# A change to a kernel

A Trainium2 kernel in raw Bass. Each change is traced through the code before it is run; then its result is given, and at the end why.

## The inputs

From the reference program:

~~~python
D_MODEL = 1024
BATCH = 1
SEQ = 256
DEPTH = 1
POOL_WIDTH = D_MODEL // 2
POOL_GROUPS = 4
POOL_GROUP_DIM = POOL_WIDTH // POOL_GROUPS
POOL_WINDOWS = (2, 4, 8, 16)
N_HEADS = 8
HEAD_DIM = 64
ATTN_WIDTH = N_HEADS * HEAD_DIM
ROT_DIM = HEAD_DIM // 4
ROPE_THETA = 500000.0
IDX_HEADS = 8
IDX_DIM = 64
TOPK_MAX = 256
Q_BLOCK = 128
N_BRANCH = 2
D_FF = 2816
CONV_WIDTH = 3
EPS = 1e-6
IN_SPLITS = (POOL_WIDTH, ATTN_WIDTH, ATTN_WIDTH, ATTN_WIDTH,
             IDX_HEADS * IDX_DIM, IDX_DIM, IDX_HEADS, N_BRANCH * D_MODEL)
D_IN = POOL_WIDTH + 3 * ATTN_WIDTH + IDX_HEADS * IDX_DIM + IDX_DIM + IDX_HEADS + N_BRANCH * D_MODEL
DEPTH_2 = 2
CTX_LEN = 256
GRID_W = 64
N_HEADS_2 = D_MODEL // HEAD_DIM
CONV_CH = D_MODEL // 2
FOURIER_CH = D_MODEL // 2
FOURIER_GROUP = 64
WIN_ROWS = 8
WIN_COLS = 16
D_FF_2 = 4 * D_MODEL
N_MOD = 6
_drawn_inputs = setup_inputs
def setup_inputs(seed=0):
    out = dict(first_inputs(seed))
    for name, value in second_inputs(seed + 1).items():
        if name != "x":
            out[name + "_2"] = value
    return out
def setup_inputs(seed=0):
    import zlib
    import numpy as np
    out = dict(_drawn_inputs(seed))
    spreads = {}
    factors = {'conv_b': 3.897,
     'norm_mix_g_2': 5.655,
     'norm_mlp_g_2': 37.856,
     'na_q_g_2': 200.0,
     'na_k_g_2': 200.0,
     'na_rpb_2': 200.0,
     'ctx_2': 8.0,
     'c_ctx_2': 8.0,
     'na_w_qkv_2': 8.0,
     'na_w_out_2': 8.0}
    for name, (base, spread) in spreads.items():
        noise = np.random.default_rng([zlib.crc32(name.encode()), seed]).standard_normal(out[name].shape)
        drawn = base * np.exp(spread * noise) if base else spread * noise
        out[name] = __import__('jax').numpy.asarray(drawn.astype(out[name].dtype))
    for name, factor in factors.items():
        out[name] = (out[name] * factor).astype(out[name].dtype)
    return out
~~~

## The kernel

This version passes the check below. Parts that the changes do not touch are left out, as marked.

~~~python
import numpy as np
import concourse.bass as bass
from concourse import mybir
P = 128
D = 1024
EPS = 1e-6
BIG = -3.0e38
GONE = -3.4e38
DFF1 = 2816
IN_CHUNKS = 38
WEIGHTS = {
    "w_in": (8, IN_CHUNKS), "pool_w": (1, 4), "w_pool": (4, 8), "w_attn": (4, 8), "w_out": (8, 8),
# ... lines 13 to 16 left out
PARAMS = {}
CONSTS = {}
SEQS = {}
def _columns(table, spec):
    at = 0
# ... lines 22 to 57 left out
NRAW, NHI = 9, 4
def weight_plan():
    plan, n = [], 0
    for name in ORDER:
# ... lines 62 to 64 left out
        kt, nt = WEIGHTS[name]
# ... lines 66 to 79 left out
SPLIT = [i for i, (name, _) in enumerate(PLAN) if name != "ada"]
SPLIT_AT = {PLAN[i]: s for s, i in enumerate(SPLIT)}
def walk(name):
    kt, nt = WEIGHTS[name]
    for blk in range(kt * nt):
# ... lines 85 to 88 left out
        if blk % 8 == 7 or blk == kt * nt - 1:
            yield "after", blk // 8
            i = UNIT[name, blk // 8] + 1
            while (name in ADA_AFTER or name in MOD_AFTER) and PLAN[i][0] == "ada" and i not in before(next_stage(name)):
                yield "ada", i
# ... lines 94 to 98 left out
def split_places():
    hi, lo, n_hi, n_lo = {}, {}, 1, 1
    for i, (name, _) in enumerate(PLAN):
        later = [s for s, at in enumerate(SPLIT) if at >= i][:3 if name == "ada" else 4]
        upto = min(later[-1] + 1 if later else len(SPLIT), sum(at < i + NRAW for at in SPLIT))
        hi[i] = range(n_hi, max(n_hi, upto))
        n_hi = max(n_hi, upto)
        ahead = max(n_hi - 1, sum(at <= i for at in SPLIT))
        lo[i] = range(n_lo, max(n_lo, ahead))
        n_lo = max(n_lo, ahead)
    return hi, lo
def mm_counts():
    unit_done, chunk_done, n = {}, {}, 0
    for i, (name, u) in enumerate(PLAN):
        if name == "ada":
# ... lines 114 to 116 left out
            continue
        kt, nt = WEIGHTS[name]
        for blk in range(8 * u, min(8 * u + 8, kt * nt)):
            chunk_end, unit_end = blk % kt == kt - 1, blk % 8 == 7 or blk == kt * nt - 1
            n += chunk_end or unit_end
            if chunk_end:
                chunk_done[name, blk // kt] = n
# ... lines 124 to 129 left out
CHUNK_AT = {key: g for g, key in enumerate(CHUNKS)}
def end_of(name):
    return CHUNK_DONE[name, WEIGHTS[name][1] - 1]
IN_TURN = {
    "residual": [("wout_r", 8), ("down_r", 8), ("xout", 8), ("about_r", 16), ("d0a_r", 16), ("d0b_r", 16), ("nao_r", 8),
                 ("d1_r", 8)],
# ... lines 136 to 151 left out
    "hidden_hi": [("H_hi", 22), ("h0a_hi", 16), ("h0b_hi", 16), ("h1_hi", 32)],
    "hidden_lo": [("H_lo", 22), ("h0a_lo", 16), ("h0b_lo", 16), ("h1_lo", 32)],
    "rescaled": [("resc_w_in", 38), ("resc_w_up", 44), ("resc_w1_1", 32)],
    "input_hi": [("O_hi", 4), ("B_hi", 4), ("mix_hi", 4), ("Z_hi", 8), ("C_hi", 4), ("D_hi", 4), ("O2_hi", 8)],
    "input_lo_v": [("O_lo", 4), ("mix_lo", 4)],
    "input_lo": [("B_lo", 4), ("Z_lo", 8), ("C_lo", 4), ("D_lo", 4), ("O2_lo", 8)],
# ... lines 158 to 161 left out
    def wait_ge(self, signal, n):
        n += signal.base
        if n > self.met.get(signal.stem, 0):
            self.eng.wait_ge(signal.sem, n)
            self.met[signal.stem] = n
class Signal:
    def __init__(self, stem, sem, base=0):
        self.stem, self.sem, self.base, self.n = stem, sem, base, 0
    def up(self):
        self.n += 1
        return 1
class Signals:
    def __init__(self, nc):
        self.nc, self.made = nc, {}
        for stem, turns in IN_TURN.items():
            sem, base = nc.alloc_semaphore("s_" + stem), 0
# ... lines 178 to 180 left out
    def __call__(self, name):
        if name not in self.made:
            self.made[name] = Signal(name, self.nc.alloc_semaphore("s_" + name))
# ... lines 184 to 191 left out
def launch_program(nc, dram, out):
# ... lines 193 to 196 left out
    MUL, ADD, SUB, MAXOP, MINOP = ALU.mult, ALU.add, ALU.subtract, ALU.max, ALU.min
    S = Signals(nc)
    base = (nc.sbuf_base + 63) // 64 * 64
    here = [base]
    def sb(name, cols, dt=f32, at=None, parts=P):
        if at is None:
            at = here[0]
            here[0] += -(-cols * 4 // 64) * 64
        return nc.alloc_sbuf_tensor_at(name, [parts, cols], dt, offset=at)[:, :]
    raw = [sb(f"raw{i}", 1024) for i in range(NRAW)]
    wlo = [sb(f"wlo{i}", 1024, f32r, at=base + 4096 * i) for i in range(NRAW)]
    whi = [sb(f"whi{i}", 1024, f32r) for i in range(NHI)]
    R = sb("R", 8 * 512).rearrange("p (c t) -> p c t", c=8)
    Ahi = sb("Ahi", 8 * 512, f32r).rearrange("p (c t) -> p c t", c=8)
# ... lines 211 to 216 stand in the diff
    con = sb("con", N_CONSTS)
    seqs = sb("seqs", N_SEQS, at=h_at + 65536 - 4 * N_SEQS)
    ada = sb("ada", 2 * 96).rearrange("p (l v c) -> p l v c", l=2, v=2)
    G = sb("G", 2 * 2 * 2 * 8).rearrange("p (l w v c) -> p l w v c", l=2, w=2, v=2)
    GF = sb("GF", 8)
    shift_out = sb("shift_out", 2)
    column = sb("column", 8)
    cond = sb("cond", 8 * 32).rearrange("p (k m) -> p k m", k=8)
    pick = sb("pick", 2 * 32).rearrange("p (v m) -> p v m", v=2)
    small = sb("small", 64)
    sq = [sb(f"sq{i}", 512) for i in range(2)]
    tmp = [sb(f"tmp{i}", 512) for i in range(6)]
    ssum = sb("ssum", 512)
    modsum = [[sb(f"modsum{pair}{v}", 1024, at=here[0] + 4096 * (2 * v + pair)) for v in range(2)] for pair in range(2)]
    X = [sb(f"X{i}", 512) for i in range(2)]
    Y = [sb(f"Y{i}", 512) for i in range(4)]
    rst = sb("rst", 512)
    ssum_g = sb("ssum_g", 256)
    ssum_c = sb("ssum_c", 256)
    if here[0] > nc.sbuf_usable_end:
        raise ValueError(f"SBUF: {here[0]} of {nc.sbuf_usable_end}")
    ps = [nc.alloc_psum_tensor(f"ps{i}", [P, 512], f32)[:, :] for i in range(8)]
    def param(name, i=0, n=1):
        at, _ = PARAMS[name]
        return par[:, at + i:at + i + n]
    def const(name, i=0, n=None):
        at, m = CONSTS[name]
        n = m if n is None else n
        return con[:, at + i:at + i + n]
    def seq_const(name, i=0, n=None):
        at, m = SEQS[name]
        n = m if n is None else n
        return seqs[:, at + i:at + i + n]
    ident = const("ident")
    LEFT, RIGHT, WHOLE = slice(0, 256), slice(256, 512), slice(0, 512)
    def plain(ap):
        return ap.bitcast(f32)
    def h32(name, cols, at):
        return sb(name, cols, at=h_at + at)
# ... lines 256 to 261 left out
    vT = h32("vT", 1024, 14336).rearrange("p (c t) -> p c t", c=4)
    vtok = h32("vtok", 1024, 18432).rearrange("p (t c) -> p t c", t=2)
    sig = h32("sig", 4096, 22528).rearrange("p (c t) -> p c t", c=16)
    upad = h32("upad", 4 * 272, 38912).rearrange("p (c t) -> p c t", c=4)
    ptmp = h32("ptmp", 2 * 272, 38912 + 4352).rearrange("p (c t) -> p c t", c=2)
    pooled = h32("pooled", 1024, 38912 + 6528).rearrange("p (c t) -> p c t", c=4)
    score = h32("score", 2 * 256, 49664).rearrange("p (b t) -> p b t", b=2)
    mask = h32("mask", 384, 52736)
# ... lines 270 to 275 stand in the diff
    AX_ = h32("AX", 2048, 8192).rearrange("p (c t) -> p c t", c=4)
    Zc = h32("Zc", 2048, 16384).rearrange("p (c t) -> p c t", c=4)
    YT = h32("YT", 4096, 24576).rearrange("p (t c m) -> p t c m", t=4, c=4)
    cv = h32("cv", 2048, 40960).rearrange("p (c t) -> p c t", c=4)
    k2 = [h32(f"k2_{i}", 512, 2048 * i) for i in range(3)]
    q2 = [h32(f"q2_{i}", 256, 6144 + 1024 * i) for i in range(3)]
    v2 = [h32(f"v2_{i}", 512, 9216 + 2048 * i).rearrange("p (t c) -> p t c", t=4) for i in range(3)]
    o2 = [h32(f"o2_{i}", 256, 15360 + 1024 * i) for i in range(2)]
    bt = [h32(f"bt{i}", 512, at).rearrange("p (b t) -> p b t", b=2) for i, at in enumerate((17408, 19456, 21504, 49152))]
    pts = [h32(f"pt{i}", 1024, 23552 + 4096 * i) for i in range(2)]
    Ohi = Hlo[:, 0:2048].rearrange("p (c t) -> p c t", c=8)
    Olo = Hlo[:, 2048:4096].rearrange("p (c t) -> p c t", c=8)
    Ehi, Elo = [x.rearrange("p c t -> p (c t)")[:, :8 * 258].rearrange("p (c t) -> p c t", c=8) for x in (Ahi, Alo)]
    E_hi, E_lo = Ahi[:, :, RIGHT], Alo[:, :, RIGHT]
    def Hc(c, T):
        return Hhi[:, c * T:(c + 1) * T], Hlo[:, c * T:(c + 1) * T]
# ... lines 292 to 299 left out
    def z_parts(c):
        return (Ahi[:, c, LEFT], Alo[:, c, LEFT]) if c < 4 else (Zhi[:, c - 4], Zlo[:, c - 4])
    def softmax_columns(h):
        at = 8 + 8 * (h % 4)
        return [small[:, at + 2 * i:at + 2 * i + 2] for i in range(3)]
# ... lines 305 to 308 left out
    values_after = {u: p for p, u in enumerate(product_after)}
# ... lines 310 to 325 left out
    def sync_program(e):
        w = Waits(e)
        def load(i):
            name, u = PLAN[i]
            cols = dram[name].shape[2]
            if i >= NRAW and PLAN[i - NRAW][0] == "ada" and PLAN[i - NRAW][1] in MOD:
                w.wait_ge(S("mod"), PLAN[i - NRAW][1] - MOD.start + 1)
            elif i >= NRAW:
                w.wait_ge(S("mm"), UNIT_DONE[i - NRAW])
# ... lines 335 to 340 left out
        def load_bias(h):
            w.wait_ge(S("mm"), end_of("w2_0b"))
# ... lines 343 to 345 left out
        for h in range(2):
            e.dma_start(R[:, 4 * h:4 * h + 4, 0:256], dram["x"][:, 4 * h:4 * h + 4]).then_inc(S(f"x{h}").sem, 16)
# ... lines 348 to 351 left out
        for i in range(NRAW, len(PLAN)):
            if i == 24:
                e.dma_start(R[:, :, 256:512], dram["ctx"]).then_inc(S("ctx").sem, 16)
# ... lines 355 to 357 left out
            at = i - (NRAW - 1)
            if at == UNIT["na_in", 0] - 1:
                for h in range(4):
                    load_bias(h)
            if at > 0 and PLAN[at][0] == "na_in":
                _, scores, _ = attend2(PLAN[at][1])
                if scores and scores[1] == 1 and scores[0] < 6:
                    for x in range(2):
                        load_bias(2 * scores[0] + 4 + x)
        for c in range(8):
            w.wait_ge(S("d1_r"), c + 1)
            e.dma_start(out[:, c], R[:, c, LEFT]).then_inc(S("out").sem, 16)
        w.wait_ge(S("out"), 128)
# ... lines 371 to 377 stand in the diff
                g = CHUNK_AT[name, n]
                o = ps[g % 3][:, :Tn]
                if g >= 3:
                    signal, count = bank_left(*CHUNKS[g - 3])
                    w.wait_ge(S(signal), count)
                for k in range(kt):
                    blk = n * kt + k
                    s = SPLIT_AT[name, blk // 8]
                    c = blk % 8 * 128
                    w_hi = whi[s % NHI][:, c:c + 128]
                    w_lo = wlo[SPLIT[s] % NRAW][:, c:c + 128]
                    ah, al = acts(k)
                    ah, al = ah[:, :Tn], al[:, :Tn]
                    last = k == kt - 1
# ... lines 392 to 397 stand in the diff
                        e.matmul(o, w_lo, ah, start=False, stop=False)
# ... lines 399 to 406 stand in the diff
                        e.matmul(o, w_hi, al, start=False, stop=False)
                        low_ready(s)
                        m = e.matmul(o, w_lo, ah, start=False, stop=last)
                        if last or end:
                            m.then_inc(S("mm").sem, 1)
                    if last and during:
                        during(n)
                    if midway and k == kt // 2 - 1:
                        midway(n)
                    if end and following:
                        following(blk // 8)
        def low_ready(s):
            w.wait_ge(S("wlo"), s + 1)
        def ready(signal, per=1, base=0):
            def wait(k):
                w.wait_ge(S(signal), base + per * (k + 1))
            return wait
# ... lines 424 to 433 left out
        def ada_unit(i):
            iu = UNIT["ada", i]
# ... lines 436 to 445 left out
            m.then_inc(S("mm").sem, 1)
# ... lines 447 to 462 left out
        def ada_following(name, u):
            i = UNIT[name, u] + 1
            while PLAN[i][0] == "ada" and i not in before(next_stage(name)):
                ada_unit(PLAN[i][1])
                i += 1
# ... lines 468 to 481 left out
        def row_sum(bank, total, last, part_signal, part, square_signal, square, done):
# ... lines 483 to 485 left out
            e.matmul(bank, const("ones"), last, start=False, stop=True).then_inc(S(done).sem, 1)
# ... lines 487 to 498 left out
        def first_chunk():
            o = ps[0][:, :256]
            w.wait_ge(S("whi"), 1)
            def high(ks):
                for k in ks:
                    w.wait_ge(S("e0_hi"), k + 1)
                    e.matmul(o, whi[0][:, 128 * k:128 * k + 128], E_hi[:, k], start=k == 0, stop=False)
            def low(ks):
                for k in ks:
                    w.wait_ge(S("e0_lo"), k + 1)
                    m = e.matmul(o, whi[0][:, 128 * k:128 * k + 128], E_lo[:, k], start=False, stop=k == 7)
                return m
            def weight_low(ks):
                low_ready(0)
# ... lines 513 to 519 left out
            low(range(4, 8)).then_inc(S("mm").sem, 1)
# ... lines 521 to 594 left out
        def after_in(u):
# ... lines 596 to 603 left out
            ada_following("w_in", u)
        first_chunk()
        linear("w_in", 256, lambda k: (E_hi[:, k], E_lo[:, k]), ready("e0_hi"), ready("e0_lo"), during=during_in,
               following=after_in, begin=1)
        s = SPLIT_AT["pool_w", 0]
        w_hi, w_lo = whi[s % NHI], wlo[SPLIT[s] % NRAW]
        for n in range(4):
            g = CHUNK_AT["pool_w", n]
            o = ps[g % 3][:, :256]
            signal, count = bank_left(*CHUNKS[g - 3])
            w.wait_ge(S(signal), count)
            w.wait_ge(S("whi"), s + 1)
            w.wait_ge(S("B_hi"), n + 1)
            e.matmul(o, w_hi[:, 128 * n:128 * n + 128], Ahi[:, 4 + n, LEFT], start=True, stop=False)
            w.wait_ge(S("B_lo"), n + 1)
            e.matmul(o, w_hi[:, 128 * n:128 * n + 128], Alo[:, 4 + n, LEFT], start=False, stop=False)
            low_ready(s)
# ... lines 621 to 627 stand in the diff
            written("w_up", n)
        linear("w_up", 256, lambda k: (E_hi[:, k], E_lo[:, k]), ready("e1_hi"), ready("e1_lo"), during=during_up,
               following=lambda u: ada_following("w_up", u))
# ... lines 631 to 637 stand in the diff
        def during_ab(n):
            c = n - 1
            if 0 <= c < 4:
                w.wait_ge(S("ab"), c + 1)
                w.wait_ge(S("seqs"), 16)
                for t4 in range(4):
                    f = 4 * c + t4
                    if f >= 2:
# ... lines 646 to 659 left out
        linear("ab_in", 512, lambda k: (Ahi[:, k], Alo[:, k]), n2_hi, n2_lo, during=during_ab)
        w.wait_ge(S("ab_yt"), 16)
        for c in range(4):
# ... lines 663 to 665 left out
            for q in range(2):
                for n, (tile, part, tab) in enumerate(((0, 0, "c_seq"), (0, 128, "s_seq"), (1, 0, "c_seq"), (1, 128, "s_seq"))):
# ... lines 668 to 674 left out
        linear("ab_out", 512, lambda k: (Ahi[:, k], Alo[:, k]), C_hi, C_lo)
# ... lines 676 to 682 left out
        linear("w1_0a", 512, lambda k: (Ahi[:, k], Alo[:, k]), ready("m0_hi", 2), ready_low("m0_lo", "m0_lp", 2),
               during=lambda n: mod_summed("w1_0a", n))
        linear("w2_0a", 512, lambda k: Hc(k, 512), ready("h0a_hi"), ready("h0a_lo"), during=lambda n: written("w2_0a", n))
        linear("w1_0b", 512, lambda k: (Ahi[:, k], Alo[:, k]), ready("m0_hi", 2), ready_low("m0_lo", "m0_lp", 2),
               during=lambda n: mod_summed("w1_0b", n))
        linear("w2_0b", 512, lambda k: Hc(k, 512), ready("h0b_hi"), ready("h0b_lo"), during=lambda n: written("w2_0b", n))
# ... lines 689 to 703 left out
        def head_sum(j, src, T, n):
            w.wait_ge(S("na"), n + 1)
            o = turn_bank("norm", j)[:, :T]
# ... lines 707 to 738 left out
        def during_na(n):
            m = n - 1
            if 0 <= m < 24:
                if norm2(m):
                    j, _, T = norm2(m)
                    head_sum(j, sq[j % 2][:, :T], T, m)
# ... lines 745 to 761 left out
        linear("na_in", lambda n: 256 if NA_CHUNKS[n][0] == "q" else 512, lambda k: (Ahi[:, k], Alo[:, k]), ready("na_hi", 2),
               ready_low("na_lo", "na_lp", 2), during=during_na, midway=lambda n: after_na(n - 1))
        def out_part(n, pairs):
# ... lines 765 to 768 left out
            w.wait_ge(S("whi"), s + 1)
            low_ready(s)
            for k in pairs:
                w_hi = whi[s % NHI][:, 128 * k:128 * k + 128]
                w_lo = wlo[SPLIT[s] % NRAW][:, 128 * k:128 * k + 128]
                w.wait_ge(S("O2_hi"), k + 1)
                e.matmul(o, w_hi, Ohi[:, k], start=k == 0, stop=False)
                e.matmul(o, w_lo, Ohi[:, k], start=False, stop=False)
                w.wait_ge(S("O2_lo"), k + 1)
                m = e.matmul(o, w_hi, Olo[:, k], start=False, stop=k == 7)
                if k == 7:
                    m.then_inc(S("mm").sem, 1)
# ... lines 781 to 791 left out
        linear("na_out", 256, lambda k: (Ohi[:, k], Olo[:, k]), ready("O2_hi"), ready("O2_lo"), begin=3)
        def during_1(n):
            if n == 0:
                row_sum(ps[4][:, :256], ssum[:, :256], sq[1][:, :256], "m1_part", 6, "m1_sq", 8, "m1_sum")
        def e2_hi(k):
            w.wait_ge(S("e2_shift"), 2)
            w.wait_ge(S("e2_hi"), k + 1)
        def e2_lo(k):
# ... lines 800 to 806 stand in the diff
            i = SPLIT[s]
            cols = dram[PLAN[i][0]].shape[2]
            w.wait_ge(S(f"load{i % NRAW}"), 16 * (i // NRAW + 1))
            if s >= NHI:
                w.wait_ge(S("mm"), UNIT_DONE[SPLIT[s - NHI]])
            e.activation(whi[s % NHI][:, :cols], raw[i % NRAW][:, :cols], ACT.Copy).then_inc(S("whi").sem, 1)
        def his(i):
            for s in HI_AT[i]:
                hi(s)
        def product(name, n):
            w.wait_ge(S("mm"), CHUNK_DONE[name, n])
            return ps[CHUNK_AT[name, n] % 3]
        def early_hi(st, into, c, cols, gain):
            e.activation(into[:, c, :cols.stop - cols.start], R[:, c, cols], ACT.Copy, scale=gain).then_inc(S(st + "_hi").sem, 1)
# ... lines 821 to 826 left out
        def shifted_hi(st, c, x, cols, layer, which, count):
            for i, q in enumerate(range(cols.start // 256, cols.stop // 256)):
                w.wait_ge(S(st + "_t"), count + i + 1)
                e.activation(Ahi[:, c, half(q)], x[:, half(i)], ACT.Identity,
                             bias=ada[:, layer, q, 24 * which + c:24 * which + c + 1]).then_inc(S(st + "_hi").sem, 1)
# ... lines 832 to 838 left out
        hi(0)
# ... lines 840 to 862 left out
        def out1_hi(p):
            w.wait_ge(S("pv"), p + 1)
            e.activation(Ahi[:, p, LEFT], ps[3][:, 0:256], ACT.Copy).then_inc(S("O_hi").sem, 1)
        def pooled_hi(g):
            w.wait_ge(S("pooled"), g + 1)
            e.activation(Ahi[:, 4 + g, LEFT], pooled[:, g], ACT.Copy).then_inc(S("B_hi").sem, 1)
        for what, i in walk("w_in"):
# ... lines 870 to 877 left out
            if what == "ada":
# ... lines 879 to 903 left out
        for what, i in walk("pool_w"):
            if what == "unit":
                his(UNIT["pool_w", 0])
            if what == "chunk":
                e.activation(Ahi[:, 4 + i, LEFT], product("pool_w", i)[:, :256], ACT.Copy,
                             scale=param("pool_scale", i)).then_inc(S("mix_hi").sem, 1)
        def merged_hi(c):
            w.wait_ge(S("z2"), c + 1)
            w.wait_ge(S("mm"), end_of("w_attn"))
            e.activation(z_parts(c)[0], z2[:, c], ACT.Copy).then_inc(S("Z_hi").sem, 1)
# ... lines 914 to 922 left out
        def after_out(c):
            w.wait_ge(S("wout_r"), c + 1)
# ... lines 925 to 947 left out
        def up_hi(m):
            c = m // 2
            w.wait_ge(S("up_ab"), c + 1)
            e.activation(Hc(c, 256)[0], tmp[m % 4][:, :256], ACT.Copy).then_inc(S("H_hi").sem, 1)
        def up_finish(m):
            silu(m) if m % 2 == 0 else up_hi(m)
        for what, i in walk("w_up"):
# ... lines 955 to 958 left out
            if what == "chunk":
# ... lines 960 to 966 left out
                if n >= 4:
                    w.wait_ge(S("up_ab"), n // 2 - 1)
                    w.wait_ge(S("H_lo"), n // 2 - 1)
# ... lines 970 to 974 left out
        def square_down(c):
            w.wait_ge(S("down_r"), c + 1)
# ... lines 977 to 982 left out
        def context_step(u):
# ... lines 984 to 990 left out
            if 7 <= u <= 14:
                c = u - 7
                w.wait_ge(S("nc_t"), c + 1)
                e.activation(Ahi[:, c, RIGHT], nc_x[c % 5][:, :256], ACT.Identity,
                             bias=ada[:, 0, 1, c:c + 1]).then_inc(S("nc_hi").sem, 1)
# ... lines 996 to 1009 left out
        for c in range(8):
            w.wait_ge(S("n2_t"), c + 1)
            e.activation(Ahi[:, c, LEFT], tmp[c % 5][:, :256], ACT.Identity, bias=ada[:, 0, 0, c:c + 1]).then_inc(S("n2_hi").sem, 1)
# ... lines 1013 to 1017 left out
        for what, i in walk("ab_in"):
            if what == "unit":
                his(UNIT["ab_in", i])
            if what == "chunk":
                c = i % 4
                if i < 8:
                    e.activation((F if i < 4 else AX_)[:, c], product("ab_in", i), ACT.Copy).then_inc(S("ab").sem, 1)
# ... lines 1025 to 1029 left out
        w.wait_ge(S("mm"), end_of("ab_in"))
        for c in range(4):
            w.wait_ge(S("ab_v"), c + 5)
            e.activation(Ahi[:, c], cv[:, c], ACT.Copy).then_inc(S("C_hi").sem, 1)
        for c in range(4):
            w.wait_ge(S("D_x"), c + 1)
            e.activation(Ahi[:, 4 + c], tmp[c], ACT.Copy).then_inc(S("D_hi").sem, 1)
# ... lines 1037 to 1063 left out
        def hidden_hi(st, n, T):
            w.wait_ge(S(st + "_sq"), n + 1)
            e.activation(Hc(n, T)[0], tmp[n % 5][:, :T], ACT.Copy).then_inc(S(st + "_hi").sem, 1)
        for x in "ab":
# ... lines 1068 to 1070 left out
            for what, i in walk(name):
# ... lines 1072 to 1075 left out
                if what == "chunk":
                    if i:
                        if x == "b" and i == 1:
                            w.wait_ge(S("mm"), end_of("w2_0a"))
# ... lines 1080 to 1101 left out
        w.wait_ge(S("mm"), end_of("w2_0b"))
# ... lines 1103 to 1141 left out
        for what, i in walk("na_in"):
            if what == "unit":
                his(UNIT["na_in", i])
            if what == "chunk":
                n = i
                c = NA_CHUNKS[n][1]
                if norm2(n - 1):
                    j, _, T = norm2(n - 1)
                    head_root(j, T)
                o = product("na_in", n)
                if norm2(n):
                    j, dst, T = norm2(n)
# ... lines 1154 to 1156 left out
                    e.activation(dst, o[:, :T], ACT.Copy).then_inc(S("na_copy").sem, 1)
                    if c:
                        w.wait_ge(S("hn_sum"), j - 1)
                    e.activation(sqr[:, :T], o[:, :T], ACT.Square).then_inc(S("na").sem, 1)
# ... lines 1161 to 1169 left out
        w.wait_ge(S("mm"), end_of("na_in"))
        w.wait_ge(S("pv2"), 8)
        for x in (256, 257):
            e.activation(Ehi[:, :, x], ada[:, 1, 0, 24:32], ACT.Copy).then_inc(S("e2_shift").sem, 1)
# ... lines 1174 to 1191 left out
        for what, i in walk("w1_1"):
            if what == "unit":
                his(UNIT["w1_1", i])
            if what == "chunk":
# ... lines 1196 to 1202 left out
                if n >= 5:
                    w.wait_ge(S("h1_lo"), n - 4)
# ... lines 1205 to 1209 left out
    def vector_program(e):
        w = Waits(e)
        own = S("v_step")
        def lo(s):
            i = SPLIT[s]
            cols = dram[PLAN[i][0]].shape[2]
            w.wait_ge(S("whi"), s + 1)
# ... lines 1217 to 1221 left out
        def product(name, n):
            w.wait_ge(S("mm"), CHUNK_DONE[name, n])
            return ps[CHUNK_AT[name, n] % 3]
        def early_lo(st, hi, into, c, cols, gain):
            w.wait_ge(S(st + "_hi"), c + 1)
            e.scalar_tensor_tensor(into[:, c, :256], R[:, c, cols], gain, plain(hi[:, c, :256]), MUL, SUB).then_inc(S(st + "_lo").sem, 1)
        def mean_inverse(st, r, total):
            w.wait_ge(S(st + "_sum"), 1)
            e.tensor_scalar(r, total, 1.0 / D, EPS, MUL, ADD).then_inc(own.sem, own.up())
# ... lines 1231 to 1237 left out
        def ada_copied(quad):
            if quad < 3:
                w.wait_ge(S("mm"), UNIT_DONE[UNIT["ada", 16 * quad + 15]])
# ... lines 1241 to 1316 left out
        def index_sum(job):
# ... lines 1318 to 1320 left out
            for x in range(2):
# ... lines 1322 to 1328 left out
                else:
                    w.wait_ge(S("idx_acc"), j)
                    e.scalar_tensor_tensor(acc, r, weight, acc, MUL, ADD).then_inc(S("idx_acc").sem, 1)
        masked = set()
        def index_largest(b, rounds):
# ... lines 1334 to 1336 left out
            if b not in masked:
# ... lines 1338 to 1340 left out
                e.tensor_tensor(score[:, b, diag], score[:, b, diag], const("causal"), ADD).then_inc(own.sem, own.up())
            for _ in range(rounds):
                w.wait_ge(own, own.n)
                e.max(small[:, 0:8], acc).then_inc(own.sem, own.up())
                w.wait_ge(own, own.n)
                e.match_replace(acc, small[:, 0:8], acc, GONE).then_inc(own.sem, own.up())
        def index_mask(b):
            diag = slice(256 * b, 256 * b + 128)
            w.wait_ge(own, own.n)
            e.tensor_scalar(mask[:, BLOCK[b]], score[:, b, :128 * (b + 1)], GONE, BIG, ALU.not_equal, MUL).then_inc(own.sem, own.up())
            w.wait_ge(own, own.n)
            e.tensor_tensor(mask[:, diag], mask[:, diag], const("causal"), MINOP).then_inc(S("mask").sem, 1)
        def scores1(p):
            for x in range(2):
# ... lines 1355 to 1360 left out
                e.scalar_tensor_tensor(X[x][:, 0:384], ps[4 + x][:, 0:384], 0.125, mask, MUL, ADD).then_inc(S("sc_x").sem, 1)
# ... lines 1362 to 1371 left out
        def out1_lo(p):
            w.wait_ge(S("O_hi"), p + 1)
            e.tensor_tensor(Alo[:, p, LEFT], ps[3][:, 0:256], plain(Ahi[:, p, LEFT]), SUB).then_inc(S("O_lo").sem, 1)
        for what, i in walk("w_in"):
# ... lines 1376 to 1404 left out
            if what == "ada":
                ada_place(i)
        los(UNIT["pool_w", 0])
        for i in range(4):
            o = product("pool_w", i)[:, :256]
            w.wait_ge(S("mix_hi"), i + 1)
            e.scalar_tensor_tensor(Alo[:, 4 + i, LEFT], o, param("pool_scale", i), plain(Ahi[:, 4 + i, LEFT]),
                                   MUL, SUB).then_inc(S("mix_lo").sem, 1)
        w.wait_ge(S("sig"), 16)
        for what, i in walk("w_attn"):
            if what == "unit":
                los(UNIT["w_attn", i])
            if what == "chunk":
                o = product("w_attn", i)[:, :256]
                e.scalar_tensor_tensor(branch[:, i], sig[:, 8 + i], 1.0, o, ADD, MUL).then_inc(S("ya").sem, 1)
        for what, i in walk("w_pool"):
            if what == "unit":
                los(UNIT["w_pool", i])
            if what == "chunk":
                o = product("w_pool", i)[:, :256]
                w.wait_ge(S("B_lo"), 4)
                e.scalar_tensor_tensor(z2[:, i], sig[:, i], 1.0, o, ADD, MUL).then_inc(S("yp").sem, 1)
                w.wait_ge(S("yp"), i + 1)
                w.wait_ge(S("ya"), i + 1)
                e.tensor_tensor(z2[:, i], z2[:, i], branch[:, i], ADD).then_inc(S("z2").sem, 1)
        for what, i in walk("w_out"):
            if what == "unit":
                los(UNIT["w_out", i])
# ... lines 1433 to 1440 stand in the diff
            if what == "ada":
                ada_place(i)
        def up_taps(n):
            o, x = Y[n % 4][:, :256], tmp[n % 4][:, :256]
            ch = n // 2 + 22 * (n % 2)
            w.wait_ge(S("resc_w_up"), n + 1)
            w.wait_ge(S("up_x"), n + 1)
            e.scalar_tensor_tensor(x[:, 1:256], o[:, 0:255], param("conv_w", 44 + ch), x[:, 1:256], MUL, ADD).then_inc(own.sem, own.up())
            w.wait_ge(own, own.n)
            e.scalar_tensor_tensor(x[:, 2:256], o[:, 0:254], param("conv_w", ch), x[:, 2:256], MUL, ADD).then_inc(S("up_conv").sem, 1)
        for what, i in walk("w_up"):
# ... lines 1452 to 1462 left out
            if what == "ada":
# ... lines 1464 to 1468 left out
        def context_lo(c):
            w.wait_ge(S("nc_hi"), c + 1)
            w.wait_ge(S("nc_t"), c + 1)
            e.scalar_tensor_tensor(Alo[:, c, RIGHT], nc_x[c % 5][:, :256], ada[:, 0, 1, c:c + 1], plain(Ahi[:, c, RIGHT]),
                                   ADD, SUB).then_inc(S("nc_lo").sem, 1)
        def context_step(u):
            if u == 6:
                mean_inverse("nc", rst[:, RIGHT], ps[4][:, :256])
            if 7 <= u <= 14:
# ... lines 1478 to 1481 left out
                e.scalar_tensor_tensor(nc_x[c % 5][:, :256], R[:, c, RIGHT], G[:, 0, 0, 1, c:c + 1], rst[:, RIGHT],
                                       MUL, MUL).then_inc(S("nc_t").sem, 1)
                if c >= 4:
                    context_lo(c - 4)
            if u == 15:
                for c in range(4, 8):
                    context_lo(c)
        for what, i in walk("w_down"):
# ... lines 1490 to 1497 stand in the diff
        w.wait_ge(S("nx_sum"), 1)
        e.tensor_scalar(small_m, ps[5][:, :256], EPS / D, EPS * EPS, MUL, ADD).then_inc(own.sem, own.up())
        w.wait_ge(own, own.n)
        w.wait_ge(S("ng_sum"), 1)
        e.scalar_tensor_tensor(r12, ps[4][:, :256], 1.0 / D, small_m, MUL, ADD).then_inc(own.sem, own.up())
        w.wait_ge(own, own.n)
        e.reciprocal(r12, r12).then_inc(S("ng_v").sem, 1)
        e.tensor_scalar(r1, ps[5][:, :256], 1.0 / D, EPS, MUL, ADD).then_inc(own.sem, own.up())
        w.wait_ge(S("nc_lo"), 8)
        w.wait_ge(S("GF"), 1)
        def n2_lo(c):
            w.wait_ge(S("n2_hi"), c + 1)
            w.wait_ge(S("n2_t"), c + 1)
            e.scalar_tensor_tensor(Alo[:, c, LEFT], tmp[c % 5][:, :256], ada[:, 0, 0, c:c + 1], plain(Ahi[:, c, LEFT]),
                                   ADD, SUB).then_inc(S("n2_lo").sem, 1)
        for c in range(8):
# ... lines 1514 to 1516 left out
            e.scalar_tensor_tensor(tmp[c % 5][:, :256], R[:, c, LEFT], GF[:, c:c + 1], r12, MUL, MUL).then_inc(S("n2_t").sem, 1)
# ... lines 1518 to 1524 left out
        def final_norm(c):
            w.wait_ge(S("nx_r"), 1)
            w.wait_ge(S("n2_lo"), 8)
            e.scalar_tensor_tensor(R[:, c, LEFT], R[:, c, LEFT], param("g_fin", c), ssum[:, :256], MUL, MUL).then_inc(S("xout").sem, 1)
        for what, i in walk("ab_in"):
            if what == "unit":
                los(UNIT["ab_in", i])
            if what == "chunk":
# ... lines 1533 to 1539 left out
                if 8 <= n < 12:
                    w.wait_ge(S("ab"), n - 3)
                    e.tensor_tensor(Zc[:, c], product("ab_in", n), AX_[:, c], MUL).then_inc(S("ab_v").sem, 1)
                    for q in range(2):
# ... lines 1544 to 1546 left out
                        e.scalar_tensor_tensor(x[:, 1:256], z[:, 0:255], param("ab_conv", c), x[:, 1:256], MUL, ADD).then_inc(own.sem, own.up())
                        w.wait_ge(own, own.n)
                        e.scalar_tensor_tensor(x[:, 0:255], z[:, 1:256], param("ab_conv", 8 + c), x[:, 0:255], MUL, ADD).then_inc(own.sem, own.up())
                if n >= 12:
                    w.wait_ge(own, own.n)
                    e.tensor_tensor(cv[:, c], product("ab_in", n), cv[:, c], MUL).then_inc(S("ab_v").sem, 1)
# ... lines 1553 to 1558 left out
        def gated(name, made, layer, which, n, T, dest):
            o = product(name, n)
            for q in range(T // 256):
                gate = ada[:, layer, q, 24 * which + 16 + n:24 * which + 17 + n]
                e.scalar_tensor_tensor(R[:, n, half(q)], o[:, half(q)], gate, R[:, n, half(q)], MUL, ADD).then_inc(S(made).sem, 1)
        w.wait_ge(S("xout"), 8)
        for what, i in walk("ab_out"):
            if what == "unit":
                los(UNIT["ab_out", i])
            if what == "chunk":
                gated("ab_out", "about_r", 0, 0, i, 512, None)
        def column_mean(st):
            w.wait_ge(S(st + "_sum"), 1)
            m = column[:, 0:4]
            e.tensor_scalar(m, ps[4][:, 0:4], 1.0 / D, EPS, MUL, ADD).then_inc(own.sem, own.up())
            w.wait_ge(own, own.n)
            e.scalar_tensor_tensor(m, ps[4][:, 4:8], 1.0 / D, m, MUL, ADD).then_inc(own.sem, own.up())
# ... lines 1576 to 1581 left out
        def shifted_lo(st, c, x, layer, which):
            if c in (1, 3, 5):
                return
            for q in range(2):
                w.wait_ge(S(st + "_hi"), 2 * c + q + 1)
                w.wait_ge(S(st + "_t"), 2 * c + q + 1)
                e.scalar_tensor_tensor(Alo[:, c, half(q)], x[:, half(q)], ada[:, layer, q, 24 * which + c:24 * which + c + 1],
                                       plain(Ahi[:, c, half(q)]), ADD, SUB).then_inc(S(st + "_lo").sem, 1)
        def norm_whole(st, layer, which):
            for c in range(12):
                if c < 8:
# ... lines 1593 to 1598 left out
                    for q in range(2):
                        w.wait_ge(S(st + "_row"), 1)
                        e.scalar_tensor_tensor(x[:, half(q)], R[:, c, half(q)], G[:, layer, which, q, c:c + 1], ps[5][:, half(q)],
# ... lines 1602 to 1635 left out
        for _ in range(2):
            e.tensor_tensor(m, m, r, MUL).then_inc(own.sem, own.up())
            w.wait_ge(own, own.n)
        e.tensor_scalar(m, m, -0.5, 1.5, MUL, ADD).then_inc(own.sem, own.up())
# ... lines 1640 to 1648 left out
        def head_mean(j, T):
# ... lines 1650 to 1653 left out
            e.tensor_scalar(tmp[j % 2][:, :T], bank[:, :T], 1.0 / 64, EPS, MUL, ADD).then_inc(S("na_bank").sem, 1)
        def head_out(j, T, dst, gain):
# ... lines 1656 to 1658 left out
            e.scalar_tensor_tensor(dst, dst, gain, tmp[2 + j % 2][:, :T], MUL, MUL).then_inc(S("hn_out").sem, 1)
# ... lines 1660 to 1664 left out
        def scores2(p, b):
            for x in range(2):
# ... lines 1667 to 1675 left out
                e.scalar_tensor_tensor(X[x][:, 0:256], bank[:, 0:256], 0.125, bt[h % 4][:, b], MUL, ADD).then_inc(S("na_bias").sem, 1)
# ... lines 1677 to 1707 left out
        def during_na(n):
            if norm2(n - 2):
                j, dst, T = norm2(n - 2)
                head_out(j, T, dst, param("q_g" if j % 2 else "k_g"))
            if norm2(n - 1):
                j, _, T = norm2(n - 1)
                head_mean(j, T)
# ... lines 1715 to 1727 left out
        for x in (256, 257):
            w.wait_ge(S("e2_shift"), x - 255)
            e.tensor_tensor(Elo[:, :, x], ada[:, 1, 0, 24:32], plain(Ehi[:, :, x]), SUB).then_inc(S("e2_shift_lo").sem, 1)
        w.wait_ge(S("gain2"), 4)
        for what, i in walk("na_out"):
            if what == "unit" and i:
                los(UNIT["na_out", i])
            if what == "chunk":
                if i:
                    early_lo("e2", Ehi, Elo, i - 1, LEFT, G[:, 1, 1, 0, i - 1:i])
                gated("na_out", "nao_r", 1, 0, i, 256, None)
# ... lines 1739 to 1741 left out
        for what, i in walk("w1_1"):
            if what == "unit":
                los(UNIT["w1_1", i])
            if what == "chunk":
                n = i
                if n == 0:
                    mean_inverse("m1", rst[:, LEFT], ps[4][:, :256])
                o = product("w1_1", n)
                if n >= 2:
                    w.wait_ge(S("r1"), n - 1)
                e.tensor_copy(shift_out[:, n % 2:n % 2 + 1], o[:, 256:257]).then_inc(own.sem, own.up())
                rescaled("m1", "w1_1", n, rst[:, LEFT])
        for what, i in walk("w2_1"):
# ... lines 1755 to 1761 stand in the diff
        def minus_hi(done, into, x, hi):
            e.tensor_tensor(into, x, plain(hi), SUB).then_inc(S(done).sem, 1)
        def parts(st, total, squares_of):
            for c in range(1, 7):
                part(st, total, squares_of(c), c)
        def part(st, total, x, c):
            w.wait_ge(S(st + "_sq"), c + 1)
            if c > 1:
                w.wait_ge(S(st + "_part"), c - 1)
            e.tensor_tensor(total, total, x, ADD).then_inc(S(st + "_part").sem, 1)
        e.memset(cond, 0.0).then_inc(S("cond0").sem, 1)
        e.memset(pick, 0.0).then_inc(own.sem, own.up())
# ... lines 1774 to 1777 left out
        src = R[:, 4:8, LEFT]
        e.tensor_tensor(squares[1].rearrange("p (c t) -> p c t", c=4), src, src, MUL).then_inc(own.sem, own.up())
        w.wait_ge(own, own.n)
        w.wait_ge(S("squares"), 1)
        e.tensor_tensor(squares[0], squares[0], squares[1], ADD).then_inc(own.sem, own.up())
        w.wait_ge(own, own.n)
        e.tensor_tensor(squares[0][:, 0:512], squares[0][:, 0:512], squares[0][:, 512:1024], ADD).then_inc(S("square_sums").sem, 1)
        e.memset(upad[:, :, 0:16], 0.0).then_inc(own.sem, own.up())
        e.memset(ptmp[:, :, 0:16], 0.0).then_inc(own.sem, own.up())
        def pool_group(n):
# ... lines 1788 to 1790 left out
            while step < width:
                dst = ptmp[:, j]
                w.wait_ge(own, own.n)
                e.tensor_tensor(dst[:, 16:272], src[:, 16:272], src[:, 16 - step:272 - step], ADD).then_inc(own.sem, own.up())
                src, step, j = dst, step * 2, 1 - j
            w.wait_ge(own, own.n)
            e.tensor_scalar(pooled[:, n], src[:, 16:272], 1.0 / width, 1.0, MUL, MUL).then_inc(own.sem, own.up())
            w.wait_ge(own, own.n)
            w.wait_ge(S("con"), 16)
            e.tensor_tensor(pooled[:, n, 0:16], src[:, 16:32], const("rcnt", 16 * n, 16), MUL).then_inc(own.sem, own.up())
# ... lines 1801 to 1812 left out
        for what, i in walk("w_in"):
            if what == "unit" and i - 1 in SCORES:
                probabilities1(SCORES[i - 1])
            if what == "chunk":
                if i - 3 in ROPE:
# ... lines 1818 to 1821 left out
                    e.tensor_tensor(x, x, const("rope_c"), MUL).then_inc(own.sem, own.up())
                    w.wait_ge(own, own.n)
                    w.wait_ge(S("rope_s"), j + 1)
                    e.tensor_tensor(rope_into[j], x, X[j % 2][:, :256], ADD).then_inc(S("rope").sem, 1)
                if 18 <= i < 22:
                    pool_group(i - 18)
                for g in POOLED_AT.get(i, ()):
                    w.wait_ge(S("B_hi"), g + 1)
                    minus_hi("B_lo", Alo[:, 4 + g, LEFT], pooled[:, g], Ahi[:, 4 + g, LEFT])
        for c in range(8):
            hi, lo = z_parts(c)
            w.wait_ge(S("Z_hi"), c + 1)
            minus_hi("Z_lo", lo, z2[:, c], hi)
        parts("n1", ssum[:, :256], lambda c: sq[c % 2][:, :256])
        for c in range(22):
# ... lines 1837 to 1841 left out
            w.wait_ge(S("H_hi"), c + 1)
            hi, lo = Hc(c, 256)
            minus_hi("H_lo", lo, b, hi)
# ... lines 1845 to 1848 left out
        for c in range(4):
            w.wait_ge(S("C_hi"), c + 1)
            minus_hi("C_lo", Alo[:, c], cv[:, c], Ahi[:, c])
        for c in range(4):
            w.wait_ge(S("D_hi"), c + 1)
            minus_hi("D_lo", Alo[:, 4 + c], tmp[c], Ahi[:, 4 + c])
        parts("m0", ssum, lambda c: sq[c % 2])
        def shifted_lo(st, layer, which):
            for c in (1, 3, 5):
                for q in range(2):
                    x = tmp[c % 5][:, half(q)]
                    w.wait_ge(S(st + "_hi"), 2 * c + q + 1)
                    e.tensor_tensor(x, x, plain(Ahi[:, c, half(q)]), SUB).then_inc(own.sem, own.up())
                    w.wait_ge(own, own.n)
                    e.tensor_scalar(Alo[:, c, half(q)], x, 1.0, ada[:, layer, q, 24 * which + c:24 * which + c + 1],
                                    MUL, ADD).then_inc(S(st + "_lp").sem, 1)
        def hidden(st, nt, T, ramp):
            for n in range(nt + 1):
                if n:
                    w.wait_ge(S(st + "_hi"), n)
                    minus_hi(st + "_lo", Hc(n - 1, T)[1], tmp[(n - 1) % 5][:, :T], Hc(n - 1, T)[0])
                if n < nt:
                    x = tmp[n % 5][:, :T]
# ... lines 1872 to 1878 left out
        def head_newton(j, T):
            m, r = tmp[j % 2][:, :T], tmp[2 + j % 2][:, :T]
            w.wait_ge(S("hn_exp"), j + 1)
            for _ in range(2):
                e.tensor_tensor(m, m, r, MUL).then_inc(own.sem, own.up())
                w.wait_ge(own, own.n)
            e.tensor_scalar(m, m, -0.5, 1.5, MUL, ADD).then_inc(own.sem, own.up())
# ... lines 1886 to 1904 left out
        for what, i in walk("na_in"):
            if what == "chunk" and norm2(i - 1):
                j, _, T = norm2(i - 1)
# ... lines 1908 to 1978 left out
        for name, (at, k) in table.items():
# ... lines 1980 to 1991 left out
def kernel(**inputs):
# ... lines 1993 to 2001 left out
    up = a["w_up"][0].reshape(D, 2, 22, P).transpose(0, 2, 1, 3).reshape(D, 2 * DFF1)
# ... lines 2003 to 2039 left out
~~~

## The check

Each version is built for the chip and then run in the instruction-level simulator with its race detector on. The run must end, and the outputs must be finite and agree with the reference within bounds. A version can fail by a data race, a semaphore race, a deadlock, NaN or inf, wrong values, a read of memory that it has not written, or a refusal by the build. The simulator fills memory that was never written with NaN and refuses most reads of bytes that still belong to an earlier tile. The race detector takes semaphore waits and drains, with what follows from them, as order. Queue order serves between TensorE's matmuls and transposes, except in the row-tile case below; on another engine it does not order a compute instruction's write after an earlier compute instruction's read, whatever the distance. It also counts as data races, when nothing orders them, two engines on one PSUM bank and 32-partition quadrant, reads included; two matmuls from different row tiles of one tiling mode into one bank and quadrant; and two Pool instructions in which different Q7 cores both read or both write the same 16 partitions, the cores being counted from each operand's start partition. A wait on an engine's compute instruction covers its earlier compute instructions. Most reads of SBUF or PSUM bytes last written under another tensor's name are refused, padding included.

## Change 1, to the kernel above

~~~diff
--- before.py
+++ after.py
@@ -211,6 +211,8 @@
     Alo = sb("Alo", 8 * 512, f32r).rearrange("p (c t) -> p c t", c=8)
     h_at = here[0]
     here[0] += 65536
+    A2 = sb("A2", 16 * 512, f32r, at=here[0] - 65536 - 32768).rearrange("p (x c t) -> p c x t", x=2, c=8)
+    H2 = sb("H2", 16384, f32r, at=h_at).rearrange("p (x c t) -> p c x t", x=2, t=256)
     Hhi = sb("Hhi", 8192, f32r, at=h_at)
     Hlo = sb("Hlo", 8192, f32r, at=h_at + 32768)
     par = sb("par", N_PARAMS)
@@ -270,6 +272,7 @@
     wtok = h32("wtok", 2 * 128, 58880).rearrange("p (b c) -> p b c", b=2)
     branch = h32("branch", 2048, 0).rearrange("p (c t) -> p c t", c=8)
     z2 = h32("z2", 2048, 38912).rearrange("p (c t) -> p c t", c=8)
+    Z2 = sb("Z2", 2048, f32r, at=h_at + 47104).rearrange("p (x c t) -> p c x t", x=2, c=4)
     Zhi, Zlo = [sb(f"Z{x}", 1024, f32r, at=h_at + 47104 + 4096 * i).rearrange("p (c t) -> p c t", c=4)
                 for i, x in enumerate(("hi", "lo"))]
     F = h32("F", 2048, 0).rearrange("p (c t) -> p c t", c=4)
@@ -371,7 +374,8 @@
     def tensor_program(e):
         w = Waits(e)
         bank6 = [None]
-        def linear(name, T, acts, hi_ready, lo_ready, during=None, following=None, midway=None, begin=0):
+        def linear(name, T, acts, hi_ready, lo_ready, during=None, following=None, midway=None, begin=0,
+                   both=None):
             kt, nt = WEIGHTS[name]
             for n in range(begin, nt):
                 Tn = T(n) if callable(T) else T
@@ -392,6 +396,18 @@
                     end = blk % 8 == 7
                     w.wait_ge(S("whi"), s + 1)
                     hi_ready(k)
+                    if both and not (kt == 8 and n == 0):
+                        lo_ready(k)
+                        e.matmul(ps[g % 3].rearrange("p (x t) -> p x t", x=2), w_hi, both(k), start=k == 0, stop=False)
+                        low_ready(s)
+                        m = e.matmul(o, w_lo, ah, start=False, stop=last)
+                        if last or end:
+                            m.then_inc(S("mm").sem, 1)
+                        if last and during:
+                            during(n)
+                        if end and following:
+                            following(blk // 8)
+                        continue
                     e.matmul(o, w_hi, ah, start=k == 0, stop=False)
                     if kt == 8 and n == 0 and name not in EARLY:
                         low_ready(s)
@@ -399,8 +415,8 @@
                         if last:
                             for x in range(8):
                                 lo_ready(x)
-                                m = e.matmul(o, whi[s % NHI][:, 128 * x:128 * x + 128], acts(x)[1][:, :Tn],
-                                             start=False, stop=x == 7)
+                                m = e.matmul(ps[g % 3][:, 256:512] if both else o, whi[s % NHI][:, 128 * x:128 * x + 128],
+                                             acts(x)[1][:, :Tn], start=False, stop=x == 7)
                             m.then_inc(S("mm").sem, 1)
                     else:
                         lo_ready(k)
@@ -621,7 +637,8 @@
             e.matmul(o, w_lo[:, 128 * n:128 * n + 128], Ahi[:, 4 + n, LEFT], start=False, stop=True).then_inc(S("mm").sem, 1)
         linear("w_attn", 256, lambda k: (Ahi[:, k], Alo[:, k]), ready("O_hi"), ready("O_lo"))
         linear("w_pool", 256, lambda k: (Ahi[:, 4 + k], Alo[:, 4 + k]), ready("mix_hi"), ready("mix_lo"))
-        linear("w_out", 256, z_parts, ready("Z_hi"), ready("Z_lo"), following=lambda u: ada_following("w_out", u))
+        linear("w_out", 256, z_parts, ready("Z_hi"), ready("Z_lo"), following=lambda u: ada_following("w_out", u),
+               both=lambda k: A2[:, k, :, 0:256] if k < 4 else Z2[:, k - 4])
         def during_up(n):
             if n == 0:
                 row_sum(ps[4][:, :256], ssum[:, :256], sq[1][:, :256], "n1_part", 6, "n1_sq", 8, "n1_sum")
@@ -631,7 +648,7 @@
         def after_down(u):
             if u == 4:
                 row_sum(ps[4][:, :256], ssum_c, X[0][:, 256:512], "nc_part", 6, "nc_sq", 8, "nc_sum")
-        linear("w_down", 256, lambda k: Hc(k, 256), ready("H_hi"), ready("H_lo"), following=after_down)
+        linear("w_down", 256, lambda k: Hc(k, 256), ready("H_hi"), ready("H_lo"), following=after_down, both=lambda k: H2[:, k])
         row_sum(ps[5][:, :256], ssum[:, :256], sq[0][:, :256], "nx_part", 6, "nx_sq", 8, "nx_sum")
         w.wait_ge(S("nc_v"), 1)
         row_sum(ps[4][:, :256], ssum_g, sq[1][:, :256], "ng_part", 6, "ng_sq", 8, "ng_sum")
@@ -800,7 +817,7 @@
             w.wait_ge(S("e2_shift_lo"), 2)
             w.wait_ge(S("e2_lo"), k + 1)
         linear("w1_1", 258, lambda k: (Ehi[:, k], Elo[:, k]), e2_hi, e2_lo, during=during_1)
-        linear("w2_1", 256, lambda k: Hc(k, 256), ready("h1_hi"), ready("h1_lo"))
+        linear("w2_1", 256, lambda k: Hc(k, 256), ready("h1_hi"), ready("h1_lo"), both=lambda k: H2[:, k])
     def scalar_program(e):
         w = Waits(e)
         def hi(s):
@@ -1433,8 +1450,10 @@
             if what == "chunk":
                 if i:
                     early_lo("e1", E_hi, E_lo, i - 1, LEFT, param("g_ffn", i - 1))
-                o = product("w_out", i)[:, :256]
-                e.scalar_tensor_tensor(R[:, i, LEFT], o, 0.5, R[:, i, LEFT], MUL, ADD).then_inc(S("wout_r").sem, 1)
+                o = product("w_out", i)
+                e.scalar_tensor_tensor(R[:, i, LEFT], o[:, LEFT], 0.5, R[:, i, LEFT], MUL, ADD).then_inc(own.sem, own.up())
+                w.wait_ge(own, own.n)
+                e.scalar_tensor_tensor(R[:, i, LEFT], o[:, RIGHT], 0.5, R[:, i, LEFT], MUL, ADD).then_inc(S("wout_r").sem, 1)
                 if i == 7:
                     w.wait_ge(S("wout_r"), 8)
                     early_lo("e1", E_hi, E_lo, 7, LEFT, param("g_ffn", 7))
@@ -1490,8 +1509,10 @@
             if what == "unit":
                 los(UNIT["w_down", i])
             if what == "chunk":
-                o = product("w_down", i)[:, :256]
-                e.tensor_tensor(R[:, i, LEFT], o, R[:, i, LEFT], ADD).then_inc(S("down_r").sem, 1)
+                o = product("w_down", i)
+                e.tensor_tensor(R[:, i, LEFT], o[:, LEFT], R[:, i, LEFT], ADD).then_inc(own.sem, own.up())
+                w.wait_ge(own, own.n)
+                e.tensor_tensor(R[:, i, LEFT], o[:, RIGHT], R[:, i, LEFT], ADD).then_inc(S("down_r").sem, 1)
             if what == "after":
                 context_step(i)
         r1, r12, small_m = rst[:, LEFT], X[0][:, 0:256], X[1][:, 0:256]
@@ -1755,7 +1776,10 @@
             if what == "unit":
                 los(UNIT["w2_1", i])
             if what == "chunk":
-                gated("w2_1", "d1_r", 1, 1, i, 256, None)
+                o, gate = product("w2_1", i), ada[:, 1, 0, 40 + i:41 + i]
+                e.scalar_tensor_tensor(R[:, i, LEFT], o[:, LEFT], gate, R[:, i, LEFT], MUL, ADD).then_inc(own.sem, own.up())
+                w.wait_ge(own, own.n)
+                e.scalar_tensor_tensor(R[:, i, LEFT], o[:, RIGHT], gate, R[:, i, LEFT], MUL, ADD).then_inc(S("d1_r").sem, 1)
     def gpsimd_program(e):
         w = Waits(e)
         own = S("p_step")
~~~

### Trace

Step 1. The diff, in order.
- Allocation: `A2` (16*512 f32r at `here[0] - 65536 - 32768`) and `H2` (16384 f32r at `h_at`) are new tensors under new names. `Z2` (2048 f32r at `h_at + 47104`) is a third.
- `linear` gains `both=None`. A new branch issues one 512-column matmul, then `w_lo` into the left half. The n == 0 path sends its late low products to columns 256:512.
- `w_out`, `w_down` and `w2_1` pass `both`.
- The vector program adds two halves of the bank into `R` for these three, with an `own` increment and wait between; `wout_r`, `down_r` and `d1_r` move to the second instruction.

Step 2. Addresses of `A2`. `h_at = here[0]`, then `here[0] += 65536`, so the offset is `h_at - 32768`. `Ahi` holds 8*512 columns, 16384 bytes, already a multiple of 64. `Alo` is allocated next with the same size, and `h_at` follows it at once. `A2` therefore starts exactly at `Ahi`, and x = 1 starts at 4096 elements, which is `Alo`. The view `A2[:, k, :, 0:256]` is [128, 2, 256] with steps 4096 and 1. The bytes named are the intended ones.

Step 3. Addresses of `H2` and `Z2`. 16384 = 2 * 32 * 256, so the x step is 8192 elements, 32768 bytes, which is `Hlo`'s offset. `H2[:, k]` matches `Hc(k, 256)` for k from 0 to 31. `Zhi` is at 47104 and `Zlo` 4096 bytes later; `Z2` has x step 4*256 elements = 4096 bytes. `here[0]` is not moved by any of the three because each passes `at`, so space is unchanged.

Step 4. Is the wide matmul legal? The moving operand has 2*256 = 512 columns and the output is the whole 2 KiB bank of `ps[g % 3]`, within the one-bank limit the Trainium skill gives in its PSUM page. Partitions come from dim 0 with later dims inside the row. The stationary operand stays 128 columns. No objection here.

Step 5. Accumulation bits. In the new branch, for w_down n = 0: k = 0 has `start=True` over the whole bank, writing left = hi*hi and right = hi*lo. The `w_lo` matmul follows with `start=False` into `o`, the left 256 columns, whose bits are set, so it adds. At k = 21 the last `w_lo` product has `stop=last`. The total is left + right.
In the n = 0 path of w_out, the `start` at k = 0 clears the bank's bits. The right half then receives x = 0 with `start=False` on clear bits, which overwrites, and x = 1 to 7 add. The Trainium skill's PSUM page states this rule. It does presume that "w_out" is not in `EARLY`, whose definition is not printed; otherwise the right half of chunk 0 would stay unwritten. That point is left open.

Step 6. Counts and waits. `mm_counts` adds one per `chunk_end or unit_end`; the branch increments under `last or end`, once per block, so `UNIT_DONE` and `CHUNK_DONE` still hold. `during` and `following` are called as before; no call passing `both` has `midway`. `lo_ready(k)` comes before the wide matmul, so `Z_lo`, `H_lo` or `h1_lo` covers the lower operand, and `hi_ready(k)` the upper.

Step 7. The evacuation. First read of `o[:, LEFT]` follows the wait on `mm` inside `product`. The second instruction reads `R[:, i, LEFT]` written by the first; `w.wait_ge(own, own.n)` orders it. The published signal sits on the second, so a bank release or a reader tied to `wout_r` sees both reads finished. Each VectorE instruction has one PSUM tensor input and one SBUF tensor, in `w_out` and `w2_1` with an immediate or a `[P, 1]` gate. The gate index 24*1+16+i = 40+i equals what `gated` used for layer 1, which 1, q = 0. The order and operands agree.

Step 8. Who writes the bytes behind the new names? The question concerns the check's rule that most reads of bytes last written under another tensor's name are refused. For w_out the writers are `e.activation(z_parts(c)[0], z2[:, c], ACT.Copy)` and `minus_hi("Z_lo", lo, z2[:, c], hi)`. `z_parts` returns `(Ahi[:, c, LEFT], Alo[:, c, LEFT])` for c < 4 and `(Zhi[:, c - 4], Zlo[:, c - 4])` otherwise. These names are `Ahi`, `Alo`, `Zhi`, `Zlo`, each its own `nc.alloc_sbuf_tensor_at` call with its own name through `sb`.
No printed line writes through `A2`, `Z2` or `H2`. They appear in their allocations and in the three `both` lambdas only, and the lambdas feed a matmul read.

Step 9. Could the overlap be a mere view? `Ohi` and `Elo` are slices of `Hlo` and `Alo`, made by slicing and rearranging the same tensor, and `plain` is a bitcast of one; those keep the name. `A2` is not made that way: `sb("A2", ...)` allocates anew at an old offset. `wlo` over `raw` also shares bytes, yet each name is written before it is read under that name: the load fills `raw`, and the weight-low pass signals `wlo` before the matmul reads it. That pattern does not cover `A2`.

Step 10. First occurrence. w_out n = 0 takes the old path, because `kt == 8 and n == 0` switches the branch off, and reads `Ahi`, `Alo`, `Zhi`, `Zlo` by name. At n = 1, k = 0 the tensor engine passes `hi_ready(0)` and `lo_ready(0)`, then issues the matmul with `both(0)` = `A2[:, 0, :, 0:256]`. Those bytes were last written under `Ahi` by the scalar engine and under `Alo` by GpSimd. The read is refused. It does not depend on schedule: the waits guarantee that those writes are the last ones. `H2` at w_down (written under `Hhi`/`Hlo`) and again at w2_1 would meet the same refusal later.

Step 11. Weighing. Arithmetic, bank accumulation, counts and ordering hold in the printed lines. The unseen `EARLY` could matter only for chunk 0 of w_out, whose right half would stay unwritten. The aliased read in chunk 1 of w_out is certain on every schedule and stops the run. The forecast is a refused read of bytes held under another tensor's name.

Verdict before the run: it reads memory that it has not written, or goes out of bounds (chance of passing: 4 in 100).

### Result

The version read memory that it had not written, or went out of bounds.

~~~text
RuntimeError: Attempt to read data for sbuf tensor A2_74 (id: 31) accessed memory that's potentially conflicting with
  - Ahi_72 (line 205, 
~~~

## Trying a fix

Step 10 found it: `A2_74` (id 31) is the wide read, `Ahi_72` the name that last wrote the bytes; line 205 is the return of `sb`, and the list is cut there. One allocation per pair, with every name a view, must replace `A2`, `H2` and `Z2` alike.

~~~diff
--- before.py
+++ after.py
@@ -208,12 +208,14 @@
     whi = [sb(f"whi{i}", 1024, f32r) for i in range(NHI)]
     R = sb("R", 8 * 512).rearrange("p (c t) -> p c t", c=8)
-    Ahi = sb("Ahi", 8 * 512, f32r).rearrange("p (c t) -> p c t", c=8)
-    Alo = sb("Alo", 8 * 512, f32r).rearrange("p (c t) -> p c t", c=8)
+    A_all = sb("A2", 16 * 512, f32r)
+    Ahi = A_all[:, 0:4096].rearrange("p (c t) -> p c t", c=8)
+    Alo = A_all[:, 4096:8192].rearrange("p (c t) -> p c t", c=8)
     h_at = here[0]
     here[0] += 65536
-    A2 = sb("A2", 16 * 512, f32r, at=here[0] - 65536 - 32768).rearrange("p (x c t) -> p c x t", x=2, c=8)
-    H2 = sb("H2", 16384, f32r, at=h_at).rearrange("p (x c t) -> p c x t", x=2, t=256)
-    Hhi = sb("Hhi", 8192, f32r, at=h_at)
-    Hlo = sb("Hlo", 8192, f32r, at=h_at + 32768)
+    A2 = A_all.rearrange("p (x c t) -> p c x t", x=2, c=8)
+    H_all = sb("H2", 16384, f32r, at=h_at)
+    H2 = H_all.rearrange("p (x c t) -> p c x t", x=2, t=256)
+    Hhi = H_all[:, 0:8192]
+    Hlo = H_all[:, 8192:16384]
     par = sb("par", N_PARAMS)
     con = sb("con", N_CONSTS)
@@ -273,7 +275,7 @@
     branch = h32("branch", 2048, 0).rearrange("p (c t) -> p c t", c=8)
     z2 = h32("z2", 2048, 38912).rearrange("p (c t) -> p c t", c=8)
-    Z2 = sb("Z2", 2048, f32r, at=h_at + 47104).rearrange("p (x c t) -> p c x t", x=2, c=4)
-    Zhi, Zlo = [sb(f"Z{x}", 1024, f32r, at=h_at + 47104 + 4096 * i).rearrange("p (c t) -> p c t", c=4)
-                for i, x in enumerate(("hi", "lo"))]
+    Z_all = sb("Z2", 2048, f32r, at=h_at + 47104)
+    Z2 = Z_all.rearrange("p (x c t) -> p c x t", x=2, c=4)
+    Zhi, Zlo = [Z_all[:, 1024 * i:1024 * i + 1024].rearrange("p (c t) -> p c t", c=4) for i in range(2)]
     F = h32("F", 2048, 0).rearrange("p (c t) -> p c t", c=4)
     AX_ = h32("AX", 2048, 8192).rearrange("p (c t) -> p c t", c=4)
~~~

Writers and the wide matmuls now name the same tensor in all three pairs, so ownership of the bytes agrees. Offsets and the space total stay: 8192 columns take the place of twice 4096. Two risks remain: the first chunk of `w_out` relies on `EARLY`, which is not printed, and the right half of each bank may meet a rule on accumulation that the refused read hid. Counts and waits are untouched, so a pass is likely. Chance of passing: 83 in 100.

The patched version passed the check.

The run confirms that naming the three pairs as views of shared tensors satisfies the check; the patched version was not run on a chip. The `H2` and `Z2` hunks were not tested alone. Addresses, instructions and waits stay the same, so the patch quiets the check while the program does what it did before, and it gives up no part of the change. In the simulator, neither risk in the forecast came about.

## Why change 1 failed

The rule that decides is the check's: most reads of bytes last written under another tensor's name are refused, and this matmul's read is one of them. Before the change, `linear` read these operands under `Ahi`, `Alo`, `Zhi`, `Zlo`, `Hhi` and `Hlo`, the names that their writers used, and that protected the lines.

Only the checker objects. The addresses in the code are the same either way, and `hi_ready(k)` and `lo_ready(k)` stand before the matmul, so a chip would read the intended bytes. The chip was not run.

The trace in hindsight. The forecast was right. Steps 8 and 10 decided it and hold. The byte counts of steps 2 and 3 hold on recount: 16384 + 16384 = 32768 puts `A2` at `Ahi`; 32 * 256 = 8192 elements is 32768 bytes, the offset of `Hlo`; 4 * 256 elements is 4096 bytes, the offset of `Zlo`. Step 9 rested on a partly left-out `wlo` write, and step 5 left `EARLY` open. The failure does not test that point, but the patched version keeps the same n = 0 path and passed, so in the simulator the outputs, which chunk 0 of `w_out` feeds, come out within the bounds.

To carry over. When a change adds a second allocation over existing bytes to obtain a combined access pattern, check under which tensor name those bytes were last written. This check refuses most such reads unless the pattern is a view of the tensor that the writers use.
